# A change to a kernel

A Trainium2 kernel in raw Bass. Each change is traced through the code before it is run; then its result is given, and at the end why.

## The inputs

From the reference program:

~~~python
D_MODEL = 1024
BATCH = 1
SEQ = 256
DEPTH = 2
PLE_DIM = 256
SC_WIDTH = 512
SC_CONV = 3
GLA_HEADS = 4
GLA_DK = 64
GLA_DV = 128
GLA_GATE_RANK = 16
GLA_TAU = 16.0
GLA_CHUNK = 64
MLA_HEADS = 4
MLA_NOPE = 128
MLA_ROPE = 64
MLA_V = 128
MLA_Q_RANK = 256
MLA_KV_RANK = 128
ROPE_THETA = 10000.0
Q_BLOCK = 128
N_GROUPS = 8
EXPERTS_PER_GROUP = 8
N_EXPERTS = N_GROUPS * EXPERTS_PER_GROUP
TOP_K = 2
EXPERT_HIDDEN = 256
MOE_BLOCK = 128
DN_ALPHA = (2 * DEPTH) ** 0.25
DN_BETA = (8 * DEPTH) ** -0.25
LN_EPS = 1e-5
RMS_EPS = 1e-6
GLA_QK = GLA_HEADS * GLA_DK
GLA_VW = GLA_HEADS * GLA_DV
MLA_QK = MLA_NOPE + MLA_ROPE
MLA_VW = MLA_HEADS * MLA_V
IN_SPLIT_SIZES = (SC_WIDTH, SC_WIDTH, SC_WIDTH,
                  GLA_QK, GLA_QK, GLA_VW, GLA_GATE_RANK, GLA_VW,
                  MLA_Q_RANK, MLA_KV_RANK, MLA_ROPE,
                  D_MODEL, D_MODEL, D_MODEL)
BR_WIDTH = SC_WIDTH + GLA_VW + MLA_VW
kernel_name = "hybrid_conv_gla_mla_hmoe_deepnorm"
~~~

The reference program's inputs, by name, type and shape:

~~~text
x: float32 [1, 256, 1024]
p: float32 [2, 1, 256, 256]
positions: int32 [1, 256]
ln0_g: float32 [1024]
ln0_b: float32 [1024]
w_in: float32 [2, 1024, 6608]
w_conv: float32 [2, 3, 512]
w_gla_gate: float32 [2, 16, 256]
b_gla_gate: float32 [2, 256]
gla_norm_g: float32 [2, 128]
mla_q_norm_g: float32 [2, 256]
mla_kv_norm_g: float32 [2, 128]
w_uq: float32 [2, 256, 768]
w_ukv: float32 [2, 128, 1024]
w_br: float32 [2, 1536, 1024]
w_o: float32 [2, 1024, 1024]
ln1_g: float32 [2, 1024]
ln1_b: float32 [2, 1024]
w_grp: float32 [2, 1024, 8]
b_grp: float32 [2, 8]
w_exp: float32 [2, 1024, 8, 8]
b_exp: float32 [2, 8, 8]
w_gate: float32 [2, 64, 1024, 256]
w_up: float32 [2, 64, 1024, 256]
w_down: float32 [2, 64, 256, 1024]
ln2_g: float32 [2, 1024]
ln2_b: float32 [2, 1024]
w_ple_gate: float32 [2, 1024, 1024]
b_ple_gate: float32 [2, 1024]
w_ple_up: float32 [2, 256, 1024]
ln3_g: float32 [2, 1024]
ln3_b: float32 [2, 1024]
~~~

## The kernel

This version passes the check below. Parts that the changes do not touch are left out, as marked.

~~~python
from contextlib import ExitStack
import numpy as np
import concourse.bass as bass
from concourse import mybir
F32 = mybir.dt.float32
I32 = mybir.dt.int32
U32 = mybir.dt.uint32
ALU = mybir.AluOpType
ACT = mybir.ActivationFunctionType
AX = mybir.AxisListType
D, SEQ, DEPTH, PLE = 1024, 256, 2, 256
T, K = SEQ // 128, D // 128
SC, GH, DK, DV, LR, CH = 512, 4, 64, 128, 16, 64
TAU = 16.0
MH, NOPE, ROPE, MV, QR, KVR = 4, 128, 64, 128, 256, 128
NG, EPG, NE, HID = 8, 8, 64, 256
# ... lines 17 to 19 left out
NLG = NG + NE
# ... lines 21 to 28 left out
RING = 12
SLOT = 2048
GROUPS = NE // 4
OVER = 16
ALLG = GROUPS + OVER // 4
ROUND = 2
JOBS = ["xT0_lo", "xT0_hi", "xT1_lo", "xT1_hi", "lat", "grP", "gqk", "vecT", "glr", "z", "latT", "krT", "gvQ",
        "gvR", "qn", "qr", "kn", "vv", "ktT", "ab", "qrT", "AT", "sc0", "kv0", "kv2", "sc1", "cxP", "cxQ", "pT0", "pT1",
        "glao", "uT", "yc", "none", "none"]
DVE_STEPS = ["xs_rv_ready", "first_r", "ws_rv_ready", "vg_ready", "rs_ready", "xs_cx_ready", "ws_cx_ready", "t2_cx_ready",
             "t4_cx_ready", "u_ready", "x1_half"]
BRANCHES = ("a", "c", "b")
BROW = {"a": 0, "b": 1, "c": 2}
for _b in BRANCHES:
    JOBS += [f"gate_{_b}P", f"gate_{_b}Q", f"br_{_b}0", f"br_{_b}1"]
    if _b == "a":
        JOBS += ["ybT"]
JOBS += ["mT0_lo", "mT0_hi", "mT1_lo", "mT1_hi", "wo00", "wo01", "wo10", "wo11", "x1T0_lo", "x1T0_hi", "none", "none", "logit0", "x1T1_lo", "x1T1_hi", "none",
         "none", "rank", "none", "none", "none", "none", "acc0", "acc1"]
JOBS += ["pu0", "pTr", "x2T0_hi", "pu1", "pg00", "x2T0_lo", "x2T1_hi", "pg10", "none", "x2T1_lo", "pg11", "none",
         "none", "pg01", "none", "none"]
assert len(JOBS) % 4 == 0
JOBS_OF = [len([j for j in JOBS[p::4] if j != "none"]) for p in range(4)]
UNITS = ["lat0", "lat1", "gr0", "gr1", "gqk0", "gqk1", "gv0", "gv1", "uq", "ukv", "ab0", "ab1", "ac0", "ac1",
         "ax0", "ax1"]
for _b in BRANCHES:
    UNITS += [f"gate_{_b}00", f"gate_{_b}10", f"gate_{_b}11", f"gate_{_b}01", f"wbr_{_b}0", f"wbr_{_b}1"]
UNITS += ["wo_00", "wo_01", "wo_10", "wo_11", "ln1"]
MOE0 = len(UNITS)
MOE_UNITS = ALLG * 12
TAIL = ["p", "pup", "pgw00", "pgw01", "pgw10", "pgw11", "bple", "ln2", "ln3"]
TAIL0 = MOE0 + MOE_UNITS
# ... lines 61 to 66 stand in the diff
    order, last, landings, over_landings, layers = list(range(RING)), {}, {}, {}, []
    last[order[-1]], landings[order[-1]] = 0, 1
    for L in range(DEPTH):
        r = [order[(MOE0 + i) % RING] for i in range(RING)]
        gate = [[EARLY + 5, r[0], r[1], r[2]], [EARLY + 1, EARLY + 2, SIG, MERGED]]
        up = [[r[3], r[4], EARLY, EARLY + 3], r[7:11]]
        down = [[EARLY + 4, r[5], r[6], LATE], [r[11], XSLOT, r[6], LATE]]
        slots = [order[q % RING] for q in range(MOE0)]
        for s in range(ALLG):
            slots += gate[s % 2] + up[s % 2] + down[s % 2]
        slots += [r[0], r[1], r[2], r[3], r[4], r[5], r[7], r[8], r[9]]
        prev, land, over = [], [], []
        for i in range(RING, SLOTS):
            last[i] = None
        for q, slot in enumerate(slots):
# ... lines 82 to 88 stand in the diff
        order = [r[10], r[11], r[6], r[0], r[1], r[2], r[3], r[4], r[5], r[7], r[8], r[9]]
        layers.append(dict(slots=slots, prev=prev, land=land, over=over, carried=carried))
    return layers
PLAN = plan()
SMALL_LOADS = 17
IDLE = {"first LayerNorm": 3, "first x": 1, "first xT": 1, "router": 0, "second LayerNorm": 6}
ROUND_LINKS, OVER_LINKS, TABLE_LINKS = 0, 0, 15
PAIRS = (MID - 2) // 2
def build(nc, a):
    ctx = ExitStack()
    with ctx:
        def sb(name, shape, dt=F32):
            return ctx.enter_context(nc.sbuf_tensor(name, shape, dt))
        def sem(name):
            return ctx.enter_context(nc.semaphore(name))
        ring = sb("ring", [128, RING, SLOT])
        x = sb("x", [128, T, D])
        xT = sb("xT", [128, K, SEQ])
        ident = sb("ident", [128, 128])
        gmask = sb("gmask", [128, 128], I32)
        smask = sb("smask", [128, 128])
        tri = sb("tri", [128, 128])
        ones = sb("ones", [128, 128])
        iota = sb("iota", [128, NE])
        iota32m = sb("iota32m", [128, 7])
# ... lines 114 to 151 left out
        merged = v2(oM, T, D)
# ... lines 153 to 222 left out
        NR = 4 * (ALLG + 1)
# ... lines 224 to 226 left out
        nov = v2(area(NE), NE)
        cum = v2(area(NE), NE)
        ov = v2(area(4 * OVER), 4, OVER)
        cnt = v2(area(NE), NE)
# ... lines 231 to 235 left out
        hT = pads[:, 1536:1792].rearrange("p (c n) -> p c n", c=2)
# ... lines 237 to 249 left out
        ps = ctx.enter_context(nc.psum_tensor("ps", [128, 8, 512], F32))
        full = [sem(f"job_full{p}") for p in range(4)]
        free = [sem(f"job_free{p}") for p in range(4)]
        landed = [sem(f"landed{i}") for i in range(SLOTS)]
        over_landed = [sem(f"over_landed{i}") for i in range(SLOTS)]
        ring_free = sem("ring_free")
# ... lines 256 to 263 left out
        consts, ident_ready = sem("consts"), sem("ident_ready")
        dve_chain, act_chain = sem("dve_chain"), sem("act_chain")
        pool_chain = sem("pool_chain")
        ev = {n: sem(n) for n in (
            "lat_squares lat_normed kr_ready zabs_ready lnz_ready "
            "bcum_ready exps_ready gla_in_ready ktF_ready qr_ready "
            "ya_ready max0_ready exp0_ready "
            "soft0_ready max1_ready exp1_ready soft1_ready o_squares "
            "xp0_ready xp_ready xp_high_ready gmax_ready gexp_ready dtop_ready etop_ready asg0_ready asg_ready over_ready table_ready "
            "alpha_ready acc_begun router_sums_ready "
            "first_rv silu_ready_rs cs_ready ang_ready").split()}
        dve_steps = sem("dve_steps")
        for n in DVE_STEPS:
            ev[n] = dve_steps
        ws_ready, xs_ready = sem("weight_sums"), sem("x_sums")
        rv_full, rv_read = sem("rv_products"), sem("rv_products_read")
        cx_full, cx_read = sem("cx_products"), sem("cx_products_read")
        product_full, product_read = sem("product_full"), sem("product_read")
        branch_full, branch_read = sem("branch_products"), sem("branch_products_read")
        branch_ws, ys_ready = sem("branch_weight_sums"), sem("y_sums")
        sig_ready = sem("sig_ready")
        gate_summed, merged_ready = sem("gate_summed"), sem("merged_ready")
        sig_used, pgs_sig = sem("sig_used"), sem("ple_sigmoid")
        P_ready, gathered, xg_a, xg_d = sem("P_ready"), sem("gathered"), sem("xg_by_act"), sem("xg_by_dve")
        pwt_full, pwt_ready = sem("pwt_full"), sem("pwt_ready")
        h_full, silu_ready, h_ready = sem("h_full"), sem("silu_ready"), sem("h_ready")
        ht_full, ht_ready = sem("ht_full"), sem("ht_ready")
        y_low, y_full, y_ready, y_high = sem("y_low_full"), sem("y_full"), sem("y_ready"), sem("y_high")
        combined = sem("combined")
        out_done = sem("out_done")
        last_half, out_half = sem("last_half"), sem("out_half")
        passed = sem("waits_passed")
        power_in, power_out = sem("power_in"), sem("power_out")
        eps_added, mixed = sem("eps_added"), sem("mixed")
        first_rank, second_logits, first_P = sem("first_rank"), sem("second_logits"), sem("first_P")
        gathered_low = sem("gathered_low")
        weights_ready = sem("weights_ready")
        def bank(p, i=0):
            return 2 * (p % 4) + i
        def job(name):
            n = JOBS.index(name)
            return n % 4, len([j for j in JOBS[n % 4:n:4] if j != "none"])
        def pair(name):
            p = job(name)[0]
            return ps[:, 2 * p:2 * p + 2, :].rearrange("p a b -> p (a b)")
        def half(name, i):
            return ps[:, 2 * job(name)[0] + i, :]
        def wait_full(eng, name, L):
            p, i = job(name)
            eng.wait_ge(full[p], L * JOBS_OF[p] + (i + 1))
        def wait_free(eng, name, L):
            p, i = job(name)
            eng.wait_ge(free[p], L * JOBS_OF[p] + (i + 1))
        def wait_read(eng, name, L):
            p, i = job(name)
            eng.wait_ge(free[p], L * JOBS_OF[p] + (i + 2))
        def unit_pos(name):
            return UNITS.index(name) if name in UNITS else TAIL0 + TAIL.index(name)
        def slot_ap(i):
            if i < RING:
                return ring[:, i, :]
            if i == XSLOT:
                return x.rearrange("p t d -> p (t d)")
            o = slot0 + SLOT * (i - RING)
            return S[:, o:o + SLOT]
        def unit(name, L):
            return slot_ap(PLAN[L]["slots"][unit_pos(name)])
        def wait_unit(eng, name, L):
            q = unit_pos(name)
            eng.wait_ge(landed[PLAN[L]["slots"][q]], 16 * PLAN[L]["land"][q])
        def wait_ln3(eng, L):
            if L:
                wait_unit(eng, "ln3", L - 1)
            else:
                eng.wait_ge(landed[PLAN[0]["carried"]], 16)
# ... lines 339 to 354 left out
        def power(L, what, t=0):
# ... lines 356 to 359 left out
        def _(sp):
            def issue(q, L, src, dst):
                wait_slot(q, L)
                sp.dma_start(dst, src).then_inc(landed[PLAN[L]["slots"][q]], 16)
            def wait_slot(q, L):
                slot, prev = PLAN[L]["slots"][q], PLAN[L]["prev"][q]
                if prev is not None:
                    sp.wait_ge(ring_free, prev + 1)
                elif slot == XSLOT:
                    once(sp, "xp_high_ready", L)
                    once(sp, "acc_begun", L)
                elif slot == SIG:
                    sp.wait_ge(sig_used, 6 * L + 6)
                elif slot == MERGED:
                    wait_full(sp, "mT1_hi", L)
                elif slot in (EARLY + 1, EARLY + 2):
                    sp.wait_ge(sig_used, 6 * L + 6)
                elif slot == EARLY + 5:
                    wait_full(sp, "ybT", L)
                elif slot >= RING:
                    reader = unit_pos("wbr_b1" if slot == LATE else f"gate_{BRANCHES[-1]}01")
                    sp.wait_ge(ring_free, 1 + L * PER_LAYER + reader + 1)
            def w_rows(w, L, r0, nk, c0, nc_):
                return w[L:L + 1, r0:r0 + 128 * nk, c0:c0 + nc_].rearrange("l (k p) n -> p (l k) n", p=128)
            def rows_unit(q, L, w, r0, nk, c0, nc_):
                dst = slot_ap(PLAN[L]["slots"][q])[:, 0:nk * nc_].rearrange("p (k n) -> p k n", k=nk)
                issue(q, L, w_rows(w, L, r0, nk, c0, nc_), dst)
            def small_loads(L):
# ... lines 388 to 402 left out
                sp.dma_start(br[:, NG:NLG], a["b_exp"][L:L + 1, :].to_broadcast([128, NE])).then_inc(small, 16)
# ... lines 404 to 408 left out
            for L in range(DEPTH):
                for q, name in enumerate(UNITS):
                    if q == 4:
                        if L == 0:
                            sp.dma_start(slot_ap(PLAN[0]["carried"]), a["ln0"].rearrange("g d -> (g d)").unsqueeze(0)
                                         .to_broadcast([128, 2 * D])).then_inc(landed[PLAN[0]["carried"]], 16)
# ... lines 415 to 423 left out
                    elif name.startswith("gate_"):
                        c0 = C_GATE + D * BROW[name[5]] + 512 * int(name[6])
# ... lines 426 to 430 left out
                    elif name == "ln1":
                        issue(q, L, a["ln1"][L:L + 1, :, :].rearrange("l g d -> l (g d)")
                              .to_broadcast([128, 2 * D]), slot_ap(PLAN[L]["slots"][q]))
                def load(q, n, experts, arrived, step=None, skipped=0):
                    slot, w = PLAN[L]["slots"][q + n], (a["w_gate"], a["w_up"], a["w_down"])[n // 4]
                    if skipped:
                        sp.wait_ge(ring_free, PLAN[L]["prev"][q + n] + 1 - skipped)
                    elif step is None:
                        wait_slot(q + n, L)
                    else:
                        sp.wait_ge(ring_free, step + (PLAN[L]["prev"][q + n] + 1))
                    alone(sp)
                    src = w[bass.ds(experts[n % 4], 1), :, :]
                    src = src.rearrange("e (p k) n -> p (e k n)", k=K) if n < 8 else \
                        src.rearrange("e (p c) n -> p (e c n)", c=2)
                    sp.dma_start(slot_ap(slot), src).then_inc(arrived[slot], 16)
                def load_part(m, part, g=None, skipped=0):
                    s = m if m < MID else m + OVERG
                    if g is None:
                        experts = [L * NE + 4 * m + j for j in range(4)]
                    else:
                        experts = [g * 8 + (L * NE + 4 * m + j) for j in range(4)]
                    for n in part:
                        load(MOE0 + 12 * s, n, experts, landed, None if g is None else g * 24, skipped)
                GATE, UP, GATE_UP, DOWN_LO, DOWN_HI = range(4), range(4, 8), range(8), range(8, 10), range(10, 12)
                def load_pairs(m):
                    with sp.Fori(0, PAIRS) as g:
                        for uu in range(2):
                            load_part(m + uu, GATE_UP, g)
                            load_part(m + uu - 1, DOWN_HI, g)
                            load_part(m + uu, DOWN_LO, g)
                load_part(0, range(12))
                load_part(1, GATE_UP)
                load_part(1, DOWN_LO)
                load_pairs(2)
                once(sp, "over_ready", L)
                alone(sp)
                n_over = sp.value_load(oe[0:1, OVER:OVER + 1], min_val=0, max_val=OVER)
                with sp.If(n_over > 0):
                    load_part(MID - 1, DOWN_HI)
                    once(sp, "table_ready", L)
                    alone(sp)
                    with sp.Fori(0, OVERG // 2) as g:
                        for uu in range(2):
                            es = [sp.value_load(oe[0:1, bass.ds(g * 8 + (4 * uu + j), 1)], min_val=0, max_val=NE - 1)
                                  for j in range(4)]
                            for n in range(12):
                                load(MOE0 + 12 * (MID + uu), n, [e + L * NE for e in es], over_landed, g * 24)
                    load_part(MID, GATE_UP)
                with sp.Else():
                    load_part(MID, GATE_UP, None, 12 * OVERG)
                    load_part(MID - 1, DOWN_HI)
                    sp.sem_inc(ring_free, 12 * OVERG)
                    for q in range(MOE0 + 12 * MID, MOE0 + 12 * (MID + OVERG)):
                        sp.sem_inc(over_landed[PLAN[L]["slots"][q]], 16)
                load_part(MID, DOWN_LO)
                load_pairs(MID + 1)
# ... lines 488 to 495 stand in the diff
                        issue(q, L, a[name][L:L + 1, :, :].rearrange("l g d -> l (g d)")
                              .to_broadcast([128, 2 * D]), slot_ap(PLAN[L]["slots"][q]))
                    elif name == "p":
                        rows_unit(q, L, a["p"], 0, T, 0, PLE)
                    elif name == "pup":
                        rows_unit(q, L, a["w_ple_up"], 0, 2, 0, D)
                    elif name.startswith("pgw"):
                        rows_unit(q, L, a["w_ple_gate"], 512 * int(name[4]), 4, 512 * int(name[3]), 512)
                    elif name == "bple":
                        issue(q, L, a["b_ple_gate"][L:L + 1, :].to_broadcast([128, D]),
                              slot_ap(PLAN[L]["slots"][q])[:, 0:D])
            for t in range(T):
                for n in range(2):
                    sp.wait_ge(out_half, 2 * t + n + 1)
                    sp.dma_start(a["out"][0, 128 * t:128 * t + 128, 512 * n:512 * n + 512],
                                 x[:, t, 512 * n:512 * n + 512]).then_inc(out_done, 16)
            sp.wait_ge(out_done, 16 * 2 * T)
        @block.gpsimd
        def _(pool):
            for sm in (*free, x_ready):
                pool.sem_inc(sm, 1)
            n = 1
            def c(ins):
                nonlocal n
                n += 1
# ... lines 521 to 551 left out
            pool.iota(iota[:, :], [[1, NE]], base=0, channel_multiplier=0, allow_small_or_imprecise_dtypes=True)
# ... lines 553 to 569 left out
        def _(pe):
            mm = pe.matmul
# ... lines 572 to 575 left out
            def fm(name, units, L, nk=K, rhs=None, release=True):
# ... lines 577 to 582 left out
                for m in range(4):
                    for k in range(nk):
                        ins = mm(out[:, m * SEQ:m * SEQ + SEQ], w[k // per][:, k % per, m * 128:m * 128 + 128],
# ... lines 586 to 591 left out
            def tm_tile(name, units, L, ncols, t):
# ... lines 593 to 597 left out
                for k in range(K):
                    ins = mm(half(name, t)[:, 0:ncols], xT[:, k, 128 * t:128 * t + 128], w[k // 4][:, k % 4, :],
# ... lines 600 to 611 left out
            def flush(ins):
                if pending[0]:
                    ins.then_inc(ring_free, pending[0])
                    pending[0] = 0
            def product(out, lhsT, rhs, more=False, signal=None):
                last = lhsT.shape[1] - 1
                for k in range(last + 1):
                    ins = mm(out, lhsT[:, k, :], rhs[:, k, :], start=(k == 0 and not more), stop=(k == last),
                             skip_group_check=True)
# ... lines 621 to 629 left out
            def keep_clock(out, n):
                for _ in range(n):
                    mm(out, ident[:, :], ident[:, :].unsqueeze(1).to_broadcast([128, out.shape[1], 128]), start=True, stop=True)
# ... lines 633 to 648 left out
            def tm_quarter(name, unit_names, lhsT, L, t, n, between=None):
                start_job(name, L)
                for k in range(K):
# ... lines 652 to 655 left out
                    ins = mm(half(name, 0), lhsT[:, k, 128 * t:128 * t + 128], w[:, k % 4, :],
# ... lines 657 to 663 left out
            keep_clock(ps[:, 7, :].rearrange("p (a n) -> p a n", a=4), IDLE["first LayerNorm"])
            pe.wait_ge(pre_vec, 16)
            pe.transpose(ps[:, 6, 0:16], ln0rows, ident[0:16, 0:16]).then_inc(ln0_full, 1)
            keep_clock(ps[:, 7, :].rearrange("p (a n) -> p a n", a=4), IDLE["first x"])
            transposes_of_x("xT", 0, 0, 0)
            pe.wait_ge(lnT_ready, 1)
            keep_clock(ps[:, 7, :].rearrange("p (a n) -> p a n", a=4), IDLE["first xT"])
            for L in range(DEPTH):
# ... lines 672 to 693 left out
                for k in range(K):
                    j, n = k % 4, (LR if k == K - 1 else 32)
                    ins = mm(pair("glr")[32 * j:32 * j + n, 0:SEQ], wl[:, LR * k:LR * k + n], xT[:, k, :],
# ... lines 697 to 702 left out
                for i in range(2):
                    ins = mm(pair("z")[:, i * SEQ:i * SEQ + SEQ], wgg[:, i * 128:i * 128 + 128], glrT,
# ... lines 705 to 739 left out
                for h in range(MH):
                    for k in range(2):
                        ins = mm(pair("qn")[:, h * SEQ:h * SEQ + SEQ], wuq[:, k, h, 0:NOPE], cqT[:, k, :],
# ... lines 743 to 748 left out
                for t in range(T):
                    for k in range(2):
                        ins = mm(half("qr", t)[:, 0:MH * ROPE], cqT[:, k, 128 * t:128 * t + 128],
# ... lines 752 to 756 left out
                for h in range(MH):
                    ins = mm(pair("kn")[:, h * SEQ:h * SEQ + SEQ], wukv[:, h, 0:NOPE], ckvT, start=True, stop=True)
                end_job("kn", ins)
                start_job("vv", L)
                for t in range(T):
                    ins = mm(half("vv", t), ckvT[:, 128 * t:128 * t + 128], wukv[:, :, NOPE:NOPE + MV],
# ... lines 763 to 774 left out
                end_job("ktT", mm(half("ktT", 1)[:, 0:2 * NLG], ones[:, :], router_sums, start=True, stop=True))
# ... lines 776 to 788 left out
                for t in range(T):
                    for h in range(GH):
                        o = (t * GH + h) * 128
                        ins = mm(pair("AT")[:, o:o + 128], ke[:, h // 2, 128 * t:128 * t + 128],
                                 qpad[:, h, 128 * t:128 * t + 128], start=True, stop=True)
                end_job("AT", ins)
                def scores(name, t, nkeys):
                    start_job(name, L)
                    for h in range(MH):
                        o = h * nkeys
                        mm(pair(name)[:, o:o + nkeys], qnT[:, h, 128 * t:128 * t + 128], knT[:, h, 0:nkeys],
                           start=True, stop=False)
                        ins = mm(pair(name)[:, o:o + nkeys], qrT[:, h // 2, 128 * t:128 * t + 128],
# ... lines 802 to 808 left out
                def increments(name, chunks):
                    start_job(name, L)
                    for c in chunks:
                        p0, t = 64 * (c % 2), c // 2
                        for i in range(2):
                            ins = mm(half(name, c % 2)[:, i * 256:i * 256 + 256], kt[p0:p0 + 64, t, i, :],
# ... lines 815 to 857 left out
                for t in range(T):
                    for h in range(GH):
                        o = half("glao", t)[:, h * 128:h * 128 + 128]
                        ins = mm(o, ATm[:, t, h, :], vg[:, t, h * 128:h * 128 + 128], start=True, stop=True,
                                 skip_group_check=True)
                        for cc in range(2):
                            c = 2 * t + cc
                            if c:
                                ins = mm(o[64 * cc:64 * cc + 64, :], qpad[:, h, 64 * c:64 * c + 64],
                                         St[:, c - 1, h // 2, (h % 2) * 128:(h % 2) * 128 + 128],
                                         start=False, stop=True, skip_group_check=True)
# ... lines 869 to 880 left out
                for h in range(MH):
                    o = h * SEQ
                    ins = mm(pair("yc")[:, o:o + SEQ], vm[:, 0, h * 128:h * 128 + 128], pT0[:, h, :],
                             start=True, stop=True, skip_group_check=True)
                    if h == 0:
                        flush(ins)
                    ins = mm(pair("yc")[:, o + 128:o + 256], vm[:, 1, h * 128:h * 128 + 128], pT1[:, h, :],
                             start=False, stop=True, skip_group_check=True)
# ... lines 889 to 1001 left out
                def logits(t, n):
# ... lines 1003 to 1006 left out
                    for k in range(4 * n, 4 * n + 4):
                        ins = mm(out[:, 0:NLG], x1T[t][:, k, :], wr[:, k, :], start=(k == 0), stop=(k == K - 1))
# ... lines 1009 to 1014 left out
                def rank_of_first_tile():
# ... lines 1016 to 1018 left out
                    mm(r[:, 0:NE], tri[:, :], asg[:, 0, :], start=True, stop=True, skip_group_check=True)
                    mm(r[:, NE:3 * NE], ones[:, :], asg[:, 0, :].unsqueeze(1).to_broadcast([128, 2, NE]),
                       start=False, stop=False, skip_group_check=True).then_inc(first_rank, 1)
# ... lines 1022 to 1030 left out
                def begin_acc(t):
# ... lines 1032 to 1034 left out
                    for n in range(2):
                        if t == 1:
                            if n == 0:
                                once(pe, "x1_half", L)
                            else:
                                pe.wait_ge(xfinal, xT_turn(L, 1, t))
                                pe.sem_inc(ring_free, pending[0])
                                pending[0] = 0
                        ins = mm(half(f"acc{t}", n), alpha_ident, x[:, t, 512 * n:512 * n + 512],
                                 start=True, stop=True, skip_group_check=True)
# ... lines 1045 to 1052 left out
                def gather_of_first_tile():
# ... lines 1054 to 1056 left out
                    for k in range(K):
                        mm(ps[:, k // 4, (k % 4) * 128:(k % 4) * 128 + 128], xT[:, k, 0:128], Psel[0][:, 0, :],
                           start=(k % 4 == 0), stop=False, skip_group_check=True)
                def gather_of_second_tile(c):
                    pe.wait_ge(P_ready, c)
                    once(pe, "xp_ready", L)
                    for k in range(K):
                        if k == 4:
                            once(pe, "xp_high_ready", L)
                        ins = mm(ps[:, k // 4, (k % 4) * 128:(k % 4) * 128 + 128], xT[:, k, 128:256], Psel[0][:, 1, :],
                                 start=False, stop=True, skip_group_check=True)
# ... lines 1068 to 1071 left out
                keep_clock(ps[:, 7, :].rearrange("p (a n) -> p a n", a=4), IDLE["router"])
                once(pe, "asg_ready", L)
                r = half("rank", 0)
                mm(r[:, NE:2 * NE], tri[:, :], asg[:, 1, :], start=False, stop=True, skip_group_check=True)
                end_job("rank", mm(r[:, 2 * NE:3 * NE], ones[:, :], asg[:, 1, :], start=False, stop=True,
                                   skip_group_check=True))
                pe_release(1)
                begin_acc(1).then_inc(ev["acc_begun"], 1)
                def slot_of(s, n, arrived, count, step):
                    q = MOE0 + 12 * s + n
                    turn = 16 * PLAN[L][count][q]
                    slot = PLAN[L]["slots"][q]
                    pe.wait_ge(arrived[slot], turn if isinstance(step, int) else step * (16 if n < 10 else 32) + turn)
                    return slot_ap(slot)
                def gather(c, pb):
                    pe.wait_ge(P_ready, c)
                    for k in range(K):
                        for t in range(T):
                            ins = mm(ps[:, k // 4, (k % 4) * 128:(k % 4) * 128 + 128], xT[:, k, 128 * t:128 * t + 128],
# ... lines 1091 to 1097 left out
                def gate_up(s, arrived, count, step=0, first=False, between=None, taken=None):
                    for i in range(2):
                        w = [slot_of(s, 4 * i + j, arrived, count, step).rearrange("p (k n) -> p k n", k=K)
                             for j in range(4)]
                        for k in range(K):
                            if taken is not None and i == 0 and k % 4 == 0:
                                pe.wait_ge(xg_a if k == 0 else xg_d, taken)
                            for j in range(4):
                                ins = mm(ps[32 * j:32 * j + 32, 2, i * 256:i * 256 + 256],
                                         xgT[:, k, 32 * j:32 * j + 32], w[j][:, k, :],
                                         start=(k == 0), stop=(k == K - 1))
                                if i == 0 and k == 0 and j == 0 and not first:
                                    ins.then_inc(ring_free, 1)
                                if i == 1 and k == K - 1 and j == 2:
                                    ins.then_inc(ring_free, 3)
                        if i == 0:
                            ins.then_inc(ring_free, 4)
                            if between is not None:
                                between()
                    ins.then_inc(h_full, 1)
                def hidden_transposes(c):
                    pe.wait_ge(h_ready, c)
                    for cc in range(2):
                        ins = pe.transpose(ps[:, 3, 128 * cc:128 * cc + 128], hperm[:, cc, :], ident[:, :])
                        if cc == 0:
                            ins.then_inc(ring_free, 1)
                    ins.then_inc(ht_full, 1)
                def weight_transposes(c, pb):
                    pe.wait_ge(ht_ready, c)
                    pe.wait_ge(weights_ready, c)
# ... lines 1128 to 1143 stand in the diff
                    for t in range(T):
                        for n in range(2):
                            if t == 0 and n == 1:
                                if ends:
                                    p_transposes()
                                pe.wait_ge(y_high, c)
                            ins = mm(half(f"acc{t}", n), PwT[:, 128 * t:128 * t + 128],
                                     ysb[:, n * 512:n * 512 + 512], start=False, stop=True, skip_group_check=True)
                            if alone_behind and t == 0 and n == 0:
                                ins.then_inc(ring_free, 1)
                        if t == 0 and ends:
                            end_job("acc0", ins)
                    if ends:
                        end_job("acc1", ins)
                    else:
                        ins.then_inc(combined, 1)
                def p_transposes():
                    start_job("pTr", L)
                    wait_unit(pe, "p", L)
                    pin = unit("p", L)[:, 0:T * PLE].rearrange("p (t n) -> p t n", t=T)
                    for i in range(2):
                        for t in range(T):
                            o = i * SEQ + t * 128
                            ins = pe.transpose(pair("pTr")[:, o:o + 128], pin[:, t, i * 128:i * 128 + 128], ident[:, :])
                    end_job("pTr", ins)
                def section(s0, ends):
                    c0 = L * ALLG + s0
                    first = s0 == 0
                    def turn(uu, c, step, last=False):
                        gather(c + 2, (uu + 1) % 2)
                        hidden_transposes(c + 1)
                        gather_taken(c + 2)
                        weight_transposes(c + 1, uu % 2)
                        down(s0 + uu, landed, "land", step)
                        if last:
                            def between():
                                combine(c + 1)
                            gate_up(s0 + uu + 1, landed, "land", step, between=between)
                        else:
                            gate_up(s0 + uu + 1, landed, "land", step)
                            combine(c + 1)
                    if first:
                        gather_of_second_tile(c0 + 1)
                        wait_read(pe, "rank", L)
                    else:
                        gather(c0 + 1, 0)
                    gate_up(s0, landed, "land", first=True, taken=c0 + 1)
                    with pe.Fori(0, PAIRS) as g:
                        for uu in range(2):
                            turn(uu, g * 2 + (c0 + uu), g)
# ... lines 1194 to 1200 stand in the diff
                alone(pe)
                n_over = pe.value_load(oe[0:1, OVER:OVER + 1], min_val=0, max_val=OVER)
                with pe.If(n_over > 0):
                    with pe.Fori(0, OVERG // 2) as g:
                        for uu in range(2):
                            c = g * 2 + (L * ALLG + MID + uu + 1)
                            gather(c, 0)
                            gather_taken(c)
                            gate_up(MID + uu, over_landed, "over", g, first=True)
                            hidden_transposes(c)
                            weight_transposes(c, 0)
                            down(MID + uu, over_landed, "over", g)
                            combine(c, True)
                with pe.Else():
                    pe.drain()
                    for sm in (gathered_low, gathered, pwt_full, h_full, ht_full, y_low, y_full, combined):
                        pe.sem_inc(sm, OVERG)
                section(MID + OVERG, True)
                def ple_up(n, t):
                    if t == 0:
                        start_job(f"pu{n}", L)
                    w = unit("pup", L).rearrange("p (k n) -> p k n", k=2)
                    for k in range(2):
                        ins = mm(half(f"pu{n}", t), pT[:, k, 128 * t:128 * t + 128],
                                 w[:, k, n * 512:n * 512 + 512], start=(k == 0), stop=(k == 1))
# ... lines 1226 to 1248 left out
        def _(act):
# ... lines 1250 to 1253 left out
            def copy_out(name, L, dst, src):
                wait_full(act, name, L)
                done(name, act.copy(dst, src))
# ... lines 1257 to 1277 left out
            for L in range(DEPTH):
# ... lines 1279 to 1379 left out
                def take_gather(c):
                    act.wait_ge(gathered_low, c)
                    act.copy(xgT[:, 0:4, :].rearrange("p k n -> p (k n)"), ps[:, 0, :]).then_inc(xg_a, 1)
                def take_silu(c):
                    act.wait_ge(h_full, c)
                    act.activation(silu, ps[:, 2, 0:256], ACT.Silu).then_inc(silu_ready, 1)
                def take_hidden(c):
                    act.wait_ge(ht_full, c)
                    act.copy(hT.rearrange("p c n -> p (c n)"), ps[:, 3, 0:256]).then_inc(ht_ready, 1)
                def take_down(c):
                    act.wait_ge(y_low, c)
                    act.copy(ysb[:, 0:512], ps[:, 0, :]).then_inc(y_ready, 1)
                def section(s0):
                    c0 = L * ALLG + s0
                    take_gather(c0 + 1)
                    with act.Fori(0, MID - 1) as g:
# ... lines 1396 to 1399 left out
                    take_silu(c0 + MID)
                    take_hidden(c0 + MID)
                    take_down(c0 + MID)
# ... lines 1403 to 1406 left out
                with act.If(n_over > 0):
                    with act.Fori(0, OVERG) as g:
                        c = g + (L * ALLG + MID + 1)
# ... lines 1410 to 1417 left out
                section(MID + OVERG)
# ... lines 1419 to 1436 left out
        def _(dve):
# ... lines 1438 to 1445 left out
            def ln_stats(src, t, h):
                link(dve.bn_stats(st6[:, t, h, :], src[:, t, 512 * h:512 * h + 512]))
            def moments(t):
                dve.bn_aggr(mv[:, t, :], st6[:, t, :, :]).then_inc(power_in, 1)
            def normalise_x(src, L, what, t):
                dve.wait_ge(power_out, power(L, what, t))
                dve.tensor_scalar(x[:, t, :], src[:, t, :], mv[:, t, 0:1], rstd[:, t:t + 1],
# ... lines 1453 to 1458 left out
            def rows(slot):
                return slot_ap(slot).rearrange("p (g d) -> p g d", g=2)
            def rows_of(name, L):
                return unit(name, L).rearrange("p (g d) -> p g d", g=2)
            def rows_ln3(L):
                return rows_of("ln3", L - 1) if L else rows(PLAN[0]["carried"])
# ... lines 1465 to 1479 left out
            dve.tensor_copy(lnT[:, :], ps[:, 6, 0:16]).then_inc(lnT_ready, 1)
# ... lines 1481 to 1502 left out
            for L in range(DEPTH):
# ... lines 1504 to 1616 left out
                qv = ps[:, bank(job("qr")[0]):bank(job("qr")[0]) + 2, 0:MH * ROPE].rearrange("p t (h n) -> p t h n", h=MH)
# ... lines 1618 to 1637 left out
                ins = dve.scalar_tensor_tensor(wr, sums[:, NLG:2 * NLG].unsqueeze(1).to_broadcast([128, K, NLG]),
                                               -1.0 / D, wr, ALU.mult, ALU.add)
# ... lines 1640 to 1659 left out
                def mask_and_max(t, name, sct, n):
                    wait_full(dve, name, L)
                    src = pair(name)[:, 0:MH * n].rearrange("p (h n) -> p h n", h=MH)
                    if t == 1:
                        dve.tensor_copy(sct[:, :, 0:128], src[:, :, 0:128])
                    ins = dve.tensor_tensor(sct[:, :, n - 128:n], src[:, :, n - 128:n],
# ... lines 1666 to 1812 left out
                def branch_out(n, b):
# ... lines 1814 to 1816 left out
                    def arrived(i):
# ... lines 1818 to 1831 left out
                    arrived(1)
# ... lines 1833 to 1838 left out
                    arrived(2)
# ... lines 1840 to 1842 left out
                    arrived(3)
# ... lines 1844 to 1850 left out
                    arrived(4)
# ... lines 1852 to 1858 left out
                    arrived(5)
# ... lines 1860 to 1929 left out
                def scale_and_bias(t):
                    dve.wait_ge(x_ready, xT_turn(L, 1, t) + 1)
                    dve.wait_ge(power_out, power(L, "ln1", t))
                    for c in ((slice(0, D),) if t == 0 else (slice(0, 512), slice(512, D))):
                        ins = dve.scalar_tensor_tensor(x[:, t, c], x[:, t, c], rstd[:, t:t + 1],
                                                       rows_of("ln1", L)[:, 1, c], ALU.mult, ALU.add)
                        if c.stop < D:
# ... lines 1937 to 1977 left out
                def rank(t):
# ... lines 1979 to 1982 left out
                    link(dve.scalar_tensor_tensor(rankx[:, t, 0:NE], half("rank", 0)[:, t * NE:t * NE + NE], 1.0,
                                                  asg[:, t, :], ALU.add, ALU.mult))
                    link(dve.tensor_scalar(rankx[:, t, 0:NE], rankx[:, t, 0:NE], 1.0, None, ALU.subtract))
# ... lines 1986 to 2008 left out
                done("rank", dve.tensor_copy(cnt, half("rank", 0)[:, 2 * NE:3 * NE]))
                dve.memset(rankx[:, :, NE + OVER:NR], -1.0)
                dve.memset(wx[:, :, NE + OVER:NR], 0.0)
                wait_read(dve, "rank", L)
                dve.wait_ge(P_ready, L * ALLG + 1)
# ... lines 2014 to 2029 left out
                for t in range(T):
                    dve.tensor_scalar(wx[:, t, 0:NE], iota[:, :], rt[:, t, 25:26], rt[:, t, 23:24], ALU.is_equal, ALU.mult)
# ... lines 2032 to 2034 left out
                link(dve.tensor_tensor(wx[:, :, 0:NE], wx[:, :, 0:NE], PwT[:, 0:128].rearrange("p (t e) -> p t e", t=2), ALU.add))
                weigh_P(slice(0, 4), 0)
                def table():
                    i16 = iota[:, 0:OVER].unsqueeze(2).to_broadcast([128, OVER, NE])
                    def over_e(ap):
                        return ap.unsqueeze(1).to_broadcast([128, OVER, NE])
                    link(dve.tensor_tensor_scan(cum, ones[:, 0:NE], nov, 0.0, ALU.mult, ALU.add))
# ... lines 2042 to 2047 left out
                    signal("table_ready", dve.tensor_scalar(oe[:, 0:OVER], ov[:, 0, :], float(NE - 1), None, ALU.min))
                    link(dve.tensor_tensor(big[0], over_e(iota[:, :]),
                                           ov[:, 0, :].unsqueeze(2).to_broadcast([128, OVER, NE]), ALU.is_equal))
                    for t in range(T):
                        link(dve.tensor_tensor(big[1], big[0], over_e(rankx[:, t, 0:NE]), ALU.mult))
                        link(dve.tensor_reduce(rankx[:, t, NE:NE + OVER], big[1], AX.X, ALU.add))
                        dve.tensor_tensor(rankx[:, t, NE:NE + OVER], rankx[:, t, NE:NE + OVER], ov[:, 2, :],
                                          ALU.subtract)
                        link(dve.tensor_tensor(big[1], big[0], over_e(wx[:, t, 0:NE]), ALU.mult))
                        link(dve.tensor_reduce(wx[:, t, NE:NE + OVER], big[1], AX.X, ALU.add))
                def take_gather(c):
                    dve.wait_ge(gathered, c)
                    dve.tensor_copy(xgT[:, 4:8, :].rearrange("p k n -> p (k n)"), ps[:, 1, :]).then_inc(xg_d, 1)
                def take_hidden(c):
                    dve.wait_ge(silu_ready, c)
                    dve.tensor_tensor(hperm.rearrange("p c q -> p q c"), silu.rearrange("p (q c) -> p q c", c=2),
                                      ps[:, 2, 256:512].rearrange("p (q c) -> p q c", c=2), ALU.mult).then_inc(h_ready, 1)
                def take_PwT(c):
                    dve.wait_ge(pwt_full, c)
                    dve.tensor_copy(PwT, ps[:, 3, 256:512]).then_inc(pwt_ready, 1)
                def take_down(c):
                    dve.wait_ge(y_full, c)
                    dve.tensor_copy(ysb[:, 512:1024], ps[:, 1, :]).then_inc(y_high, 1)
# ... lines 2071 to 2076 left out
                def section(s0, m0):
                    c0 = L * ALLG + s0
# ... lines 2079 to 2097 left out
                    take_hidden(c0 + MID - 1)
                    take_gather(c0 + MID)
                    take_PwT(c0 + MID - 1)
                    take_down(c0 + MID - 1)
                    take_hidden(c0 + MID)
                    take_PwT(c0 + MID)
                    take_down(c0 + MID)
# ... lines 2105 to 2107 left out
                with dve.If(n_over > 0):
                    ch.base, ch.c = start, 0
                    dve.wait_ge(combined, L * (ALLG - 1) + MID)
                    table()
                    alone(dve)
                    assert ch.c == TABLE_LINKS
                    with dve.Fori(0, OVERG) as g:
                        ch.base, ch.c = g * OVER_LINKS + (start + TABLE_LINKS), 0
                        c = g + (L * ALLG + MID + 1)
                        build_P(bass.ds(g * 4 + NE, 4), 0, c)
                        weigh_P(bass.ds(g * 4 + NE, 4), 0)
# ... lines 2119 to 2130 left out
                build_P(slice(4 * MID, 4 * MID + 4), 0, L * ALLG + MID + OVERG + 1)
                weigh_P(slice(4 * MID, 4 * MID + 4), 0)
                section(MID + OVERG, MID)
# ... lines 2134 to 2205 left out
def kernel(**inputs):
# ... lines 2207 to 2209 left out
    lay = {
# ... lines 2211 to 2213 left out
        "w_exp": arr["w_exp"].reshape(DEPTH, D, NE), "b_exp": arr["b_exp"].reshape(DEPTH, NE),
        "w_gate": arr["w_gate"].reshape(DEPTH * NE, D, HID), "w_up": arr["w_up"].reshape(DEPTH * NE, D, HID),
        "w_down": arr["w_down"].reshape(DEPTH * NE, HID, D),
# ... lines 2217 to 2225 left out
    aps["out"] = nc.dram_tensor("out", (1, SEQ, D), F32, kind="ExternalOutput").ap()
# ... lines 2227 to 2229 left out
~~~

## The check

Each version is built for the chip and then run in the instruction-level simulator with its race detector on. The run must end, and the outputs must be finite and agree with the reference within bounds. A version can fail by a data race, a semaphore race, a deadlock, NaN or inf, wrong values, a read of memory that it has not written, or a refusal by the build. The simulator fills memory that was never written with NaN and refuses most reads of bytes that still belong to an earlier tile. The race detector takes semaphore waits and drains, with what follows from them, as order. Queue order serves between TensorE's matmuls and transposes, except in the row-tile case below; on another engine it does not order a compute instruction's write after an earlier compute instruction's read, whatever the distance. It also counts as data races, when nothing orders them, two engines on one PSUM bank and 32-partition quadrant, reads included; two matmuls from different row tiles of one tiling mode into one bank and quadrant; and two Pool instructions in which different Q7 cores both read or both write the same 16 partitions, the cores being counted from each operand's start partition. A wait on an engine's compute instruction covers its earlier compute instructions. Most reads of SBUF or PSUM bytes last written under another tensor's name are refused, padding included.

## Change 1, to the kernel above

~~~diff
--- before.py
+++ after.py
@@ -61,6 +61,7 @@
 PER_LAYER = TAIL0 + len(TAIL)
 OVERG = OVER // 4
 MID = GROUPS // 2
+LAST_DOWN = range(MOE0 + 12 * (ALLG - 1) + 8, MOE0 + 12 * ALLG)
 SIG, MERGED, EARLY, LATE, XSLOT = RING + 1, RING, RING + 2, RING + 8, RING + 9
 SLOTS = RING + 10
 def plan():
@@ -82,7 +83,7 @@
             prev.append(last.get(slot))
             last[slot] = 1 + L * PER_LAYER + q
             table = over_landings if MOE0 + 12 * MID <= q < MOE0 + 12 * (MID + OVERG) else landings
-            table[slot] = table.get(slot, 0) + 1
+            table[slot] = table.get(slot, 0) + (2 if q in LAST_DOWN else 1)
             land.append(landings.get(slot, 0))
             over.append(over_landings.get(slot, 0))
         carried = order[-1]
@@ -488,8 +489,13 @@
                 load_part(GROUPS - 1, GATE)
                 load_part(GROUPS - 2, DOWN_HI)
                 load_part(GROUPS - 1, UP)
-                load_part(GROUPS - 1, DOWN_LO)
-                load_part(GROUPS - 1, DOWN_HI)
+                for c in range(2):
+                    for n in range(4):
+                        if c == 0:
+                            wait_slot(LAST_DOWN[n], L)
+                        slot, e = PLAN[L]["slots"][LAST_DOWN[n]], L * NE + 4 * (GROUPS - 1) + n
+                        src = a["w_down"][e:e + 1, :, :].rearrange("e (p c) n -> p c (e n)", c=2)
+                        sp.dma_start(slot_ap(slot)[:, D * c:D * c + D], src[:, c, :]).then_inc(landed[slot], 16)
                 for i, name in enumerate(TAIL):
                     q = TAIL0 + i
                     if name in ("ln2", "ln3"):
@@ -1128,16 +1134,26 @@
                     for t in range(T):
                         ins = pe.transpose(ps[:, 3, 256 + 128 * t:384 + 128 * t], Pw[pb][:, t, :], ident[:, :])
                     ins.then_inc(pwt_full, 1)
-                def down(s, arrived, count, step=0):
-                    w = [slot_of(s, 8 + j, arrived, count, step).rearrange("p (c n) -> p c n", c=2) for j in range(4)]
-                    for n in range(2):
-                        for cc in range(2):
-                            for j in range(4):
-                                ins = mm(ps[32 * j:32 * j + 32, n, :], hT[:, cc, 32 * j:32 * j + 32],
-                                         w[j][:, cc, n * 512:n * 512 + 512], start=(cc == 0), stop=(cc == 1))
-                                if n == 1 and cc == 1 and j == 2:
-                                    ins.then_inc(ring_free, 3)
-                        ins.then_inc((y_low, y_full)[n], 1)
+                def down(s, arrived, count, step=0, parted=False):
+                    if parted:
+                        slots = [PLAN[L]["slots"][q] for q in LAST_DOWN]
+                        w = [slot_ap(slot).rearrange("p (c n) -> p c n", c=2) for slot in slots]
+                        order = [(n, cc) for cc in range(2) for n in range(2)]
+                    else:
+                        w = [slot_of(s, 8 + j, arrived, count, step).rearrange("p (c n) -> p c n", c=2) for j in range(4)]
+                        order = [(n, cc) for n in range(2) for cc in range(2)]
+                    for n, cc in order:
+                        if parted and n == 0:
+                            for slot, q in zip(slots, LAST_DOWN):
+                                pe.wait_ge(landed[slot], 16 * (PLAN[L]["land"][q] - 1 + cc))
+                        for j in range(4):
+                            ins = mm(ps[32 * j:32 * j + 32, n, :], hT[:, cc, 32 * j:32 * j + 32],
+                                     w[j][:, cc, n * 512:n * 512 + 512], start=(cc == 0), stop=(cc == 1),
+                                     skip_group_check=parted)
+                            if n == 1 and cc == 1 and j == 2:
+                                ins.then_inc(ring_free, 3)
+                        if cc == 1:
+                            ins.then_inc((y_low, y_full)[n], 1)
                 def combine(c, alone_behind=False, ends=False):
                     pe.wait_ge(y_ready, c)
                     pe.wait_ge(pwt_ready, c)
@@ -1194,7 +1210,7 @@
                     turn(MID - 2, c0 + MID - 2, 0, ends)
                     hidden_transposes(c0 + MID)
                     weight_transposes(c0 + MID, 1)
-                    down(s0 + MID - 1, landed, "land")
+                    down(s0 + MID - 1, landed, "land", parted=ends)
                     combine(c0 + MID, True, ends)
                 section(0, False)
                 once(pe, "over_ready", L)
~~~

### Trace

1. Hunks in order.
 - `LAST_DOWN`: the four unit indices of the last group's down weights.
 - `plan()`: a landing of those units counts 2 in `landings`, so `land` changes.
 - SP: the last `DOWN_LO` and `DOWN_HI` loads become eight half-slot DMAs, all c=0 halves first, each adding 16 to `landed[slot]`.
 - PE `down`: with `parted`, the loop order is cc outer, n inner, with a wait for each half; PSUM banks 0 and 1, `ring_free`, `y_low`, `y_full`.
 - `section`: the last `down` passes `parted=ends`.

2. Indices. GROUPS = 64/4 = 16, OVERG = 4, ALLG = 20, MID = 8. `LAST_DOWN` is MOE0+236 to MOE0+239. In `plan()`, s = 19 is odd, so its down slots are `[r[11], XSLOT, r[6], LATE]`, four distinct slots. In `load_part(15, ...)`, m = 15 ≥ MID gives s = 19, the same q. In `section(MID + OVERG, True)`, s0 = 12 and `s0 + MID - 1` = 19. Producer and consumer name the same units.

3. Does the doubled count upset other waits? The MID..MID+OVERG window covers s = 8 to 11, so s = 19 goes to `landings`. Each slot physically gets two DMAs of 16 and the table gains 2, so a later `16 * PLAN[L]["land"][q]` matches. The looped waits add `step * (16 if n < 10 else 32)` over earlier groups only, since s = 19 is outside both `Fori` loops; in layer 1 the base is one greater on both sides. `last[slot] = 1 + L * PER_LAYER + q` is untouched, so `ring_free` thresholds stay. The arithmetic closes.

4. Shapes of the DMAs. `src` is `"e (p c) n -> p c (e n)"` with e = 1, p = 128, c = 2, n = 1024: `src[:, c, :]` is [128, 1024]. The destination is `slot_ap(slot)[:, D * c:D * c + D]`, also [128, 1024], columns 0..1023 then 1024..2047 of 2048. The old layout `"p (e c n)"` put c at offset 1024c, and PE still views `"p (c n) -> p c n"`. Values match and rows are 4 KiB contiguous runs. The expert index is L·64 + 60 + n, as `load_part` formed it.

5. May a half overwrite a slot still being read? `wait_slot(LAST_DOWN[n], L)` runs in the c == 0 pass. Each `prev` is set, since all four slots were used by earlier groups: r[6] and LATE by s = 18, r[11] and XSLOT by s = 17. All four waits precede every c = 1 DMA on SP's stream, so these writes follow the last readers. `alone(sp)` is no longer called here; its body is left out, and `issue` on the plain units prints without it.

6. Does the new order hang? The waits come in the old order n = 0 to 3, and the release of s = 18's down (3 on the j == 2 matmul, the remaining one behind it) does not depend on the s = 19 down loads. PE needs only the eight DMAs that SP then issues. No cycle appears.

7. PSUM under the new order: (n,cc) = (0,0), (1,0), (0,1), (1,1). Bank 0 columns group j: start at cc = 0, then accumulate at cc = 1; bank 1 likewise. Does the start on bank 1 clear bank 0's written bits? The Trainium skill's PSUM page limits the clear to the one 2 KiB bank and the written quadrants, so no. The four j outputs are separate quadrants, `32 * j`, all with the full 128-row contraction, so no different row tiles arise.

8. Is bank 1 written too early, as it now follows four matmuls rather than eight? Its earlier content was the gather, read by DVE's `take_gather` with `xg_d`. In the last turn `gather_taken(c + 2)` comes before the next `gate_up`, whose hidden result must arrive before this `down`. The previous y in bank 1 was copied before `pe.wait_ge(y_high, c)` let `combine` proceed. On the reading side, `y_low` fires on (0,1), the last write of bank 0, and `y_full` on (1,1), the last of bank 1. So ACT reads bank 0 while PE writes bank 1 only. `ring_free` gets its 3 once, at (1,1), j = 2, as earlier, and `combine` with `alone_behind` gives the last one. This closes.

9. The half waits. SP issues, for one slot, `sp.dma_start(...c=0...).then_inc(landed[slot], 16)` and, four DMAs later, the c = 1 one on the same `landed[slot]`. Between them there is no wait on the first's completion; `wait_slot` stands only under `if c == 0`. PE then does `pe.wait_ge(landed[slot], 16 * (PLAN[L]["land"][q] - 1 + cc))`. Put B = 16·(land − 2) as the value before. At cc = 0 PE waits for B + 16, at cc = 1 for B + 32.

10. Can B + 16 be met without the first half? Both DMAs are in flight, and each adds 16 by per-engine increments. The Trainium skill's DMA page states that two DMAs in flight on one semaphore let such a wait pass early, because the later DMA's engine completions fill the count; it asks for one semaphore per in-flight slot. It also states that the queue does not give completion in FIFO order. For example, 15 from c = 0 and 1 from c = 1 reach B + 16 with one engine's share of the first half missing. So the wait can be met by different increments.

11. Does anything else order PE after the first half? Before (0,0), `down` waits only on this count; `weight_transposes` waits on `ht_ready` and `weights_ready`, which come from compute. Nothing implies the c = 0 DMA landed. The wait at cc = 1 for B + 32 is sound, being the total, but comes after the first half was read. The fault holds for all four slots, in both layers, and is reached regardless of n_over since `section(MID + OVERG, True)` stands after the `If`.

12. The older use of `landed[slot]` has one DMA in flight per slot: every reissue waits for a `ring_free` count that the readers raise after the prior landing was waited on. `out_done` has several DMAs but its wait is for the total, 16·2·T. So the partial wait is a new pattern here.

13. Weighing: layout, counts, PSUM groups and releases hold. The fault is the intermediate threshold on a semaphore shared by two unordered DMAs. The same gap leaves the matmul's read of the first half unordered with its DMA, a possible data race, but the wait is met first and is ambiguous in itself. The forecast is a semaphore race at `pe.wait_ge(landed[slot], 16 * (... - 1 + cc))` with cc = 0, in layer 0.

Verdict before the run: it fails with a semaphore race (chance of passing: 8 in 100).

### Result

The version failed with a semaphore race.

~~~text
SemaphoreRace: PE (I-4316) waits for semaphore $110 landed2 >= 192, which can be met by SP (I-1033) (incremented it to 192) and also by SP (I-1040) (incremented it to 208): on hardware the wait may pass after either.
~~~

## Trying a fix

Steps 9 and 10 found it. `landed2` is r[11] in layer 0: 11 earlier landings give 176, the c=0 DMA (I-1033) makes 192, the c=1 DMA (I-1040) 208. Each half needs its own semaphore; `over_landed` is idle by then and costs no new one.

~~~diff
--- before.py
+++ after.py
@@ -84,5 +84,7 @@
             last[slot] = 1 + L * PER_LAYER + q
             table = over_landings if MOE0 + 12 * MID <= q < MOE0 + 12 * (MID + OVERG) else landings
-            table[slot] = table.get(slot, 0) + (2 if q in LAST_DOWN else 1)
+            table[slot] = table.get(slot, 0) + 1
+            if q in LAST_DOWN:
+                over_landings[slot] = over_landings.get(slot, 0) + 1
             land.append(landings.get(slot, 0))
             over.append(over_landings.get(slot, 0))
@@ -496,5 +498,5 @@
                         slot, e = PLAN[L]["slots"][LAST_DOWN[n]], L * NE + 4 * (GROUPS - 1) + n
                         src = a["w_down"][e:e + 1, :, :].rearrange("e (p c) n -> p c (e n)", c=2)
-                        sp.dma_start(slot_ap(slot)[:, D * c:D * c + D], src[:, c, :]).then_inc(landed[slot], 16)
+                        sp.dma_start(slot_ap(slot)[:, D * c:D * c + D], src[:, c, :]).then_inc((over_landed, landed)[c][slot], 16)
                 for i, name in enumerate(TAIL):
                     q = TAIL0 + i
@@ -1146,5 +1148,5 @@
                         if parted and n == 0:
                             for slot, q in zip(slots, LAST_DOWN):
-                                pe.wait_ge(landed[slot], 16 * (PLAN[L]["land"][q] - 1 + cc))
+                                pe.wait_ge((over_landed, landed)[cc][slot], 16 * PLAN[L][("over", "land")[cc]][q])
                         for j in range(4):
                             ins = mm(ps[32 * j:32 * j + 32, n, :], hT[:, cc, 32 * j:32 * j + 32],
~~~

Each wait now counts only one outstanding DMA, and `plan()` carries both counts into layer 1. With or without overflow, `over_landed` receives its planned 16s before the first half, whose `wait_slot` follows PE's overflow section. The later overflow increments stand behind layer 1's `over_ready`. The risk is a left-out user of `over_landed`, or an ordering across the `If` that the detector does not credit. Those risks seem small. Chance of passing: 88 in 100.

The patched version passed the check.

The run confirms that one semaphore per half clears the fault; on a chip it was not run. The patch cures it and gives up no part of the change: the halves, their order and PE's early start stay. A semaphore for each half is not the only cure: by the rule below, a c = 1 DMA ordered after PE's first wait, or after the first half's completion, would make the old count safe too (not run). The three edits were tested only together. The result does not say which side of `n_over > 0` the run took in either layer, so the `over_landed` totals are confirmed only for that side. The printed lines show no other place to mend.

## Why change 1 failed

A wait that counts a DMA's increment is safe against another DMA's uncounted increment only if that increment is ordered after the wait or after the counted increments. The c = 1 half was ordered after neither, having no wait on the first half or on PE's read of it.

The Trainium skill's DMA page gives the chip's reason: engines finish independently, so completions of the later DMA can fill the count while part of the first half is missing. A chip could thus read stale weights (not run).

Before the change each down slot took one DMA per group, and PE waited for the slot's full total.

The trace in hindsight. Steps 9 and 10 decided it: two DMAs on one `landed[slot]`, and a wait for B + 16.

Step 12 is false in "every reissue waits for a `ring_free` count": `plan()` resets `last[i] = None` for slots from RING up, so in layer 1 the first reissue of SIG waits on `sig_used` and that of MERGED on `wait_full(sp, "mT1_hi", L)`. The finding does not rest on it.

Step 8 leans on `gather_taken`, whose body is left out. The patched version keeps the loop order, copies and releases, so its pass shows no fault in the layout, the slot reuse, the PSUM order or the releases in the simulator. The possible data race of step 13 did not show there either: the wait at cc = 0 now asks for the planned total of `over_landed[slot]`, which covers the first half.

To carry over. When one load is split into several DMAs so that a reader can start on a part, check that each wait is for the full total of all DMAs then in flight on its semaphore, or that every DMA it does not count is ordered after the wait or after the counted completions; otherwise an intermediate multiple of 16 does not say which DMA landed.
